# A change to a kernel

A Trainium2 kernel in raw Bass. Each change is traced through the code before it is run; then its result is given, and at the end why.

## The inputs

From the reference program:

~~~python
D_MODEL = 1024
BATCH = 1
SEQ = 256
DEPTH = 1
HEAD_DIM = 64
RMS_EPS = 1e-6
NEG_INF = -1e30
ATTN_SCALE = HEAD_DIM ** -0.5
POOL_WIDTH = 512
POOL_GROUPS = 4
POOL_GROUP_DIM = POOL_WIDTH // POOL_GROUPS
POOL_WINDOWS = (2, 4, 8, 16)
SWA_Q_HEADS = 8
SWA_KV_HEADS = 2
SWA_GROUP = SWA_Q_HEADS // SWA_KV_HEADS
SWA_WINDOW = 128
SWA_BLOCK = 128
SWA_WIDTH = SWA_Q_HEADS * HEAD_DIM
SWA_KV_WIDTH = SWA_KV_HEADS * HEAD_DIM
MOBA_HEADS = 8
MOBA_BLOCK = 256
MOBA_TOPK = 3
MOBA_Q_CHUNK = 64
MOBA_WIDTH = MOBA_HEADS * HEAD_DIM
N_BRANCH = 3
IN_SIZES = (POOL_WIDTH, POOL_WIDTH,
            SWA_WIDTH, SWA_KV_WIDTH, SWA_KV_WIDTH, SWA_WIDTH,
            MOBA_WIDTH, MOBA_WIDTH, MOBA_WIDTH, MOBA_WIDTH,
            N_BRANCH * D_MODEL)
IN_WIDTH = sum(IN_SIZES)
N_FOX_HEADS = 8
N_SB_HEADS = 8
FOX_WIDTH = N_FOX_HEADS * HEAD_DIM
SB_WIDTH = N_SB_HEADS * HEAD_DIM
N_GROUPS = 4
EXPERTS_PER_GROUP = 4
N_EXPERTS = N_GROUPS * EXPERTS_PER_GROUP
TOP_K_EXPERTS = 2
N_MOD = 6
def setup_inputs(seed=0):
    out = dict(first_inputs(seed))
    for name, value in second_inputs(seed + 1).items():
        if name != "x":
            out[name + "_2"] = value
    return out
def setup_inputs(seed=0):
    import zlib
    import numpy as np
    out = dict(_drawn_inputs(seed))
    spreads = {}
    factors = {'sink_logits': 8.0,
     'ada_b_2': 3.33,
     'norm1_g_2': 8.0,
     'b_forget_2': 8.0,
     'norm2_g_2': 5.529,
     'router_group_b_2': 8.0,
     'router_expert_b_2': 8.0,
     'final_g_2': 2.802}
    for name, (base, spread) in spreads.items():
        noise = np.random.default_rng([zlib.crc32(name.encode()), seed]).standard_normal(out[name].shape)
        drawn = base * np.exp(spread * noise) if base else spread * noise
        out[name] = jnp.asarray(drawn.astype(out[name].dtype))
    for name, factor in factors.items():
        out[name] = (out[name] * factor).astype(out[name].dtype)
    return out
~~~

## The kernel

This version passes the check below. Parts that the changes do not touch are left out, as marked.

~~~python
from contextlib import ExitStack
import numpy as np
import concourse.bass as bass
from concourse import mybir
F32 = mybir.dt.float32
F32R = mybir.dt.float32r
I32 = mybir.dt.int32
ALU = mybir.AluOpType
ACT = mybir.ActivationFunctionType
X = mybir.AxisListType.X
LN_EXP, SILU_SET = "natural_log_exp_and_others", "silu_and_others"
P = 128
T = 256
TT = T // P
D = 1024
KD = D // P
HD = 64
W512 = 512
# ... lines 19 to 25 left out
SLOTS = 64
# ... lines 27 to 31 left out
SPLIT = 4
POOL_FROM = 1
FIRST = ("cv",)
PIECES = (1, 0, 2, 3)
ADA_EARLY = 8
IN1 = dict(ax=0, az=512, bq=1024, bkv=1536, bz=1792, cq=2304, ck=2816, cv=3328, cz=3840, gate=4352)
IN2 = dict(qa=0, ka=512, va=1024, fa=1536, qb=1544, kb=2056, vb=2568, gate=3080)
VEC = {}
# ... lines 40 to 42 left out
    VEC[_name] = slice(_at, _at + _n)
    _at += _n
N_VEC = _at
CON = {}
# ... lines 47 to 69 left out
def plan():
    steps = []
    unit = lambda *u: steps.append(("unit",) + u)
    def unit_and_heads(u, n):
        if n == 2:
            steps.append(("begin",) + u)
            heads(todo)
        unit(*u)
# ... lines 78 to 87 stand in the diff
        if ada_due:
            unit("mod", ada_due.pop(0))
        if ada and not mod_only:
# ... lines 91 to 106 left out
    for name in ("cz", "bz", "az", "ax", "cq", "ck"):
        unit("fm", name, 0)
        unit("fm", name, 1)
        if name in ("ax", "ck"):
            some_ada()
# ... lines 112 to 119 stand in the diff
    for n, (u, entering) in enumerate(seq):
        unit_and_heads(u, entering)
# ... lines 122 to 131 stand in the diff
            some_ada()
    assert not todo
    steps += [("sigmoid", 16), ("y_split", "b"), ("fa_split",), ("y_split_low", "b")]
# ... lines 135 to 173 left out
            some_ada()
    some_ada(mod_only=True)
    unit("fa",)
# ... lines 177 to 184 stand in the diff
           (("proj", "f", 0, 1), 1), (("proj", "f", 1, 0), 0), (("proj", "f", 1, 1), 0)]
    for u, n in seq:
        unit_and_heads(u, n)
# ... lines 188 to 218 left out
    split = []
    for s in steps:
        split += [c for c in chunk_of(s) if c[0] != "ada" and c not in split]
    places, before = [], {}
# ... lines 223 to 231 left out
    for m, (place, first_use) in enumerate(places):
        if split[m] == FIRST:
            continue
        for i, q in enumerate(PIECES):
            at = min([place + i * (first_use - place) // (2 * SPLIT)] + [p for p, _ in places[m + 1:m + 2]])
# ... lines 237 to 240 left out
    steps = [x for i, s in enumerate(steps) for x in before.get(i, []) + [s]]
# ... lines 242 to 277 left out
def last_reader(chunk, first=False):
# ... lines 279 to 288 left out
    return slots, loads, uses, sorted((at, s) for s, at in enumerate(free))
SLOTS_OF_CHUNKS, LOADS_OF_SLOT, DENSE_LOADS, SLOTS_LEFT = place_chunks()
# ... lines 291 to 302 left out
def two_block_kernel(nc, a, out):
# ... lines 304 to 308 left out
    with ExitStack() as ctx:
        def sb(name, shape, dt=F32):
            return ctx.enter_context(nc.sbuf_tensor(name, shape, dt))
        def sem(name):
            return ctx.enter_context(nc.semaphore(name))
        rounded = {}
        def two_names(name, shape):
            at = -(-nc.sbuf_base // 32) * 32
            t = sb(name, shape)
# ... lines 318 to 332 stand in the diff
        probT = attn[:, 2:4, :]
        stat = sb("stat", [P, 10, 9])
        hstat = sb("hstat", [P, 2, 12])
        mod = sb("mod", [P, 2 * N_MOD, 4])
        aff = sb("aff", [P, 2, KD])
        c_wide = sb("c_wide", [P, KD, 32])
# ... lines 339 to 345 stand in the diff
        xn = gate_tm[:, 0]
# ... lines 347 to 352 stand in the diff
        fm4 = lambda at: work[:, at:at + 1024].rearrange("p (n t) -> p n t", n=4)
        y_high = dict(c=fm4(0), b=fm4(1024), a=fm4(2048), f=fm4(0), s=fm4(1024))
        y_low = {br: mixed[:, i] for br, i in dict(c=0, b=1, a=2, f=0, s=1).items()}
# ... lines 356 to 359 left out
        qm, km, vm, qs = fm4(0), fm4(1024), tm2(2048), fm4(3072)
        kb2, vb2 = gates[:, 16:20, :], gates[:, 20:24, :].rearrange("p k t -> p (k t)").rearrange("p (t n) -> p t n", t=TT)
        kvs = work[:, 4096:4608]
        soft = mixed[:, 2, 0:3, :].rearrange("p k t -> p (k t)").rearrange("p (b n) -> p b n", b=2)
# ... lines 364 to 374 left out
        psum = ctx.enter_context(nc.psum_tensor("psum", [P, 8, W512], F32))
        bank = [psum[:, i, :] for i in range(8)]
        unit_bank, o_bank, score_bank, trans_bank = bank[0:3], bank[3], bank[4:6], bank[6:8]
        out_bank = bank[0:4]
        gu_bank, x_bank = bank[4:6], bank[6:8]
        cs = lambda name: con[:, CON[name]]
        ident, ones = cs("ident"), cs("ones")
        x_loaded = [sem(f"x_loaded{t}") for t in range(TT)]
        ident_loaded = sem("ident_loaded")
        con_loaded = sem("con_loaded")
# ... lines 385 to 416 left out
        scores_done = sem("scores_done")
        scores_masked = sem("scores_masked")
        max_ready = sem("max_ready")
        exp_done = sem("exp_done")
        probs_ready = sem("probs_ready")
        pt_done = sem("pt_done")
        stick_ready = sem("stick_ready")
        pt_evicted = sem("pt_evicted")
        o_done = sem("o_done")
        o_evicted = sem("o_evicted")
# ... lines 427 to 432 stand in the diff
        sel_ready = sem("sel_ready")
        rounds_ready = sem("rounds_ready")
        dve_chain = sem("dve_chain")
# ... lines 436 to 460 left out
        def evicted(u):
            return (act_evicted if evictor(u) == "act" else dve_evicted), evict_count(u)
# ... lines 463 to 505 left out
        def _(sp):
# ... lines 507 to 516 left out
            first = slot(FIRST).rearrange("p (k n) -> p k n", n=W512)
            for q in pieces(FIRST):
                rows = slice(q * KD // SPLIT, (q + 1) * KD // SPLIT)
                sp.dma_start(first[:, rows, :], chunk_source(FIRST)[:, rows, :]).then_inc(first_loaded[q], 16)
            for n, c in enumerate(CHUNKS):
# ... lines 522 to 525 left out
                at, last_use = SLOTS_OF_CHUNKS[n]
# ... lines 527 to 604 left out
        def _(pe):
# ... lines 606 to 621 left out
            def unit(n, u, halves):
# ... lines 623 to 690 left out
                elif kind == "proj":
                    _, br, t, half = u
# ... lines 693 to 698 left out
                elif kind == "mT":
                    _, blk, t, half = u
                    pe.wait_ge(*evicted(("proj", "a" if blk == 1 else "s", t, half)))
# ... lines 702 to 704 left out
                elif kind == "wout":
                    _, blk, t, half = u
                    w = parts(("wout", blk, half), W512)
                    pe.wait_ge(*evicted(("mT", blk, t, 1)))
# ... lines 709 to 712 left out
                elif kind == "FT":
                    pe.wait_ge(fox_ready, 1)
# ... lines 715 to 717 left out
                elif kind == "logit":
                    t = u[1]
                    for k in range(KD):
                        if k % 4 == 0:
                            pe.wait_ge(*evicted(("hT", 2, t, k // 4)))
# ... lines 723 to 735 left out
            def operands(h):
                if h < 8:
# ... lines 738 to 800 stand in the diff
                                        skip_group_check=True)
            rank_bank = (len(UNITS) - 1) % 3
            EARLY_RESIDUALS = [i for i in range(4) if i != rank_bank][-2:]
            n, begun = 0, False
            for s in STEPS:
                if s == ("unit", "rank"):
                    pe.wait_ge(o_evicted, 16)
                    pe.wait_ge(act_evicted, evict_count([u for u in UNITS if evictor(u) == "act"][-1]))
                    pe.wait_ge(*evicted(("logit", 1)))
# ... lines 810 to 911 left out
        def _(act_e):
            links = [0]
            def link(ins):
                links[0] += 1
                ins.then_inc(act_chain, 1)
                act_e.wait_ge(act_chain, links[0])
# ... lines 918 to 1005 left out
            def probs(h):
                s = score[:, h % 2, :]
                if h < 24:
                    st = hstat[:, h % 2, :]
                    act_e.wait_ge(max_ready, h + 1)
                    if 8 <= h < 16:
                        nc.scalar.activation(st[:, 4:6], st[:, 0:2], ACT.Exp, bias=vec[:, VEC["sink"]][:, h - 8:h - 7])
                    nc.scalar.activation(s[:, 0:P], s[:, 0:P], ACT.Exp, bias=st[:, 0:1], accum_out=st[:, 2:3])
                    nc.scalar.activation(s[:, P:384], s[:, P:384], ACT.Exp, bias=st[:, 1:2], accum_out=st[:, 3:4])\
                      .then_inc(exp_done, 1)
                else:
                    z = soft[:, h % 2, :]
                    act_e.wait_ge(scores_masked, h + 1)
                    if h >= 26:
                        act_e.wait_ge(pt_done, h - 1)
                    else:
                        act_e.wait_ge(unit_done, UNITS.index(("proj", "a", 1, 1)) + 1)
                    link(nc.scalar.activation(z, s, ACT.Abs))
                    link(nc.scalar.activation(z, z, ACT.Exp, scale=-1.0))
                    nc.scalar.activation(z, z, ACT.Ln, bias=1.0).then_inc(exp_done, 1)
# ... lines 1026 to 1032 stand in the diff
                else:
                    act_e.wait_ge(stick_ready, h - 23)
                    nc.scalar.activation(probT[:, h % 2, :], score[:, h % 2, :], ACT.Exp).then_inc(pt_evicted, 1)
            def sigmoid(first_tile):
                block = 2 if first_tile < 16 and gates_made[0] >= 3 else 1
                units = [u for u in UNITS if u[0] == "tm" and u[1] in [f"{'gh'[block - 1]}{first_tile // 4 + i}" for i in range(2)]]
# ... lines 1039 to 1045 left out
            def split(c, q):
# ... lines 1047 to 1054 left out
                nc.scalar.activation(as_rounded(high(c)[:, piece]), src[:, piece], ACT.Copy).then_inc(chunk_hi, 1)
            def y_split(br):
                if br == "a":
                    act_e.wait_ge(*evicted(("mix", 1)))
                act_e.wait_ge(o_evicted, dict(a=4, c=4, b=8, f=12, s=16)[br])
                nc.scalar.activation(as_rounded(y_high[br]), y_low[br], ACT.Copy).then_inc(y_hi, 1)
            def load_final_g(i):
                if i == 0:
# ... lines 1063 to 1069 stand in the diff
                act_e.wait_ge(small_loaded, 16 * 3)
                nc.scalar.activation(as_rounded(fa_hi[:, :, :]), fa_w[:, :, :], ACT.Copy).then_inc(fa_hi_ready, 1)
            def logf():
# ... lines 1073 to 1075 left out
                nc.scalar.activation(fox[:, 1, :], fox[:, 2, :], ACT.Ln, bias=1.0).then_inc(fox_log, 1)
            n = 0
            for s in STEPS:
                if s[0] == "unit":
                    unit(n, s[1:])
                    n += 1
                elif s[0] == "norm":
# ... lines 1083 to 1092 stand in the diff
                    act_e.wait_ge(group_shifted, 1)
                    nc.scalar.activation(rt[:, 100:140], rt[:, 100:140], ACT.Exp).then_inc(group_exp, 1)
            def xg_half(it):
# ... lines 1096 to 1105 left out
            with act_e.Fori(0, rounds) as r:
                with act_e.Fori(0, PAIRS) as pair:
                    it = r * PAIRS + pair
                    for e in range(2):
                        act_e.wait_ge(gu_done, it * 2 + e + 1)
                        nc.scalar.activation(sil[HD:P, e, :], gu_bank[e][0:HD, :], ACT.Silu).then_inc(silu_done, 1)
# ... lines 1112 to 1116 left out
                    for half in range(2):
# ... lines 1118 to 1123 left out
                        nc.scalar.activation(as_rounded(y_high_pair[:, cols]), y_pair[:, cols], ACT.Copy).then_inc(y_high_ready, 1)
# ... lines 1125 to 1127 left out
        def _(pool_e):
            for s in STEPS:
                if s[0] == "split" and not low_on_dve(*s[1:]):
                    _, c, q = s
# ... lines 1132 to 1136 left out
        def _(dve):
            v = nc.vector
            links = [0]
            def link(ins):
                links[0] += 1
                ins.then_inc(dve_chain, 1)
                dve.wait_ge(dve_chain, links[0])
            dve.wait_ge(c_exp, 1)
            link(v.tensor_scalar(c_tmp[:, 1, :], c_tmp[:, 0, :], 1.0, None, ALU.add))
            link(v.reciprocal(c_tmp[:, 0, :], c_tmp[:, 1, :]))
# ... lines 1147 to 1153 stand in the diff
                dve.wait_ge(half_sumsq_ready, HALF_NORMS.index((n, t)) + 1)
                v.tensor_scalar(s[:, 8:9], s[:, 6:7], 1.0 / D, EPS, ALU.mult, ALU.add).then_inc(half_mean_ready, 1)
            def norm(n, t):
# ... lines 1157 to 1163 left out
                v.tensor_scalar(s[:, 1:2], s[:, 0:1], 1.0 / D, eps, ALU.mult, ALU.add).then_inc(ms_ready, 1)
# ... lines 1165 to 1178 left out
                else:
# ... lines 1180 to 1186 left out
                    v.tensor_scalar(xn[:, t, :], x_res[:, t, :], rstd, None, ALU.mult).then_inc(xn_ready, 1)
            def unit(n, u):
# ... lines 1189 to 1202 left out
                if kind == "hT" and u[1] == 0:
                    _, _, t, half = u
                    rows, cols = slice(4 * half, 4 * half + 4), slice(t * P, (t + 1) * P)
                    last = v.tensor_tensor(as_rounded(hT_lo[:, rows, cols]), b.rearrange("p (k t) -> p k t", k=4),
                                           was_rounded(hT[:, rows, cols]), ALU.subtract)
                elif kind == "hT":
                    _, norm_i, t, half = u
# ... lines 1210 to 1220 left out
                    if norm_i == 1:
                        link(last)
                        rows = slice(4 * half, 4 * half + 4), slice(t * P, (t + 1) * P)
                        last = v.tensor_tensor(as_rounded(hT_lo[:, rows[0], rows[1]]), hT_lo[:, rows[0], rows[1]],
                                               was_rounded(hT[:, rows[0], rows[1]]), ALU.subtract)
                elif kind == "mT":
                    _, blk, t, half = u
# ... lines 1228 to 1242 left out
                elif kind == "mod":
                    c = u[1]
                    if c // 2 in (2, 5):
                        dve.wait_ge(gate_rows_loaded, 16)
                        row = gate_rows[:, c // 2 == 5, (c % 2) * W512:(c % 2 + 1) * W512]
# ... lines 1248 to 1251 left out
                elif kind == "proj":
                    _, br, t, half = u
                    place = dict(c=2, b=1, a=0, f=0, s=1)
                    at = lambda br: gate_tm[:, place[br], t, half * W512:(half + 1) * W512]
# ... lines 1256 to 1261 left out
                elif kind == "wout":
                    _, blk, t, half = u
# ... lines 1264 to 1266 left out
                    else:
                        dve.wait_ge(dve_evicted, evict_count(u) - 1)
                        link(v.tensor_tensor(tmp, b[:, :], gate_rows[:, 0, half * W512:(half + 1) * W512], ALU.mult))
                        last = v.tensor_tensor(x, x, tmp, ALU.add)
                elif kind == "logit":
# ... lines 1272 to 1278 stand in the diff
                    pos = rt[:, 300:336].rearrange("p (t e) -> p t e", t=TT)
                    sel = rt[:, 0:32].rearrange("p (t e) -> p t e", t=TT)
                    link(v.scalar_tensor_tensor(pos[:, :, 0:16], b[:, 0:32].rearrange("p (t e) -> p t e", t=TT), 1.0,
# ... lines 1282 to 1286 left out
            def pool():
                dve.wait_ge(*evicted(("fm", "ax", 1)))
# ... lines 1289 to 1302 left out
            def split_low(c, q):
# ... lines 1304 to 1307 left out
            def y_split_low(br):
                dve.wait_ge(y_hi, Y_SPLITS.index(br) + 1)
                v.tensor_tensor(as_rounded(y_low[br]), y_low[br], was_rounded(y_high[br]), ALU.subtract).then_inc(y_split_done, 1)
            def fa_split():
                dve.wait_ge(fa_hi_ready, 1)
                v.tensor_tensor(as_rounded(fa_w[:, :, :]), fa_w[:, :, :], was_rounded(fa_hi[:, :, :]), ALU.subtract).then_inc(fa_split_done, 1)
            def mods(i):
                c = (2, 8)[i]
                dve.wait_ge(*evicted(("mod", c + 1)))
# ... lines 1317 to 1329 stand in the diff
                    else:
                        dve.wait_ge(pt_evicted, h - 1)
                mask = cs("mask_causal" if h < 8 or 16 <= h < 24 else "mask_swa" if h < 16 else "mask_strict")
                if 16 <= h < 24:
                    v.scalar_tensor_tensor(s[:, 0:P], b[:, 0:P], foxT[:, 0, h - 16:h - 15], mask[:, 0:P], ALU.add, ALU.add)
                    v.scalar_tensor_tensor(s[:, P:384], b[:, P:384], foxT[:, 1, h - 16:h - 15], mask[:, P:384], ALU.add, ALU.add)\
# ... lines 1336 to 1374 stand in the diff
            def logf():
                dve.wait_ge(fox_log, 1)
# ... lines 1377 to 1382 stand in the diff
                more = rt[:, scratch:scratch + 16 * n].rearrange("p (n i j) -> p n i j", n=n, i=4)
                same = rt[:, scratch + 16 * n:scratch + 32 * n].rearrange("p (n i j) -> p n i j", n=n, i=4)
                tie = cs("tie").rearrange("p (i j) -> p i j", i=4).unsqueeze(1).to_broadcast([P, n, 4, 4])
                v.tensor_tensor(more, other, own, ALU.is_gt)
                link(v.tensor_tensor(same, other, own, ALU.is_equal))
                link(v.tensor_tensor(same, same, tie, ALU.mult))
# ... lines 1389 to 1395 stand in the diff
            def route():
                dve.wait_ge(*evicted(("logit", 1)))
                fours = TT + TT * 4
# ... lines 1399 to 1413 left out
                v.tensor_tensor(sel, two, top.unsqueeze(2).to_broadcast([P, 8, 4]), ALU.mult).then_inc(sel_ready, 1)
# ... lines 1415 to 1430 left out
            def slots():
                dve.wait_ge(*evicted(("rank",)))
# ... lines 1433 to 1438 left out
                v.tensor_scalar(n_rounds[:, :], r[:, 3:4], 1.0, None, ALU.add).then_inc(rounds_ready, 1)
# ... lines 1440 to 1442 left out
            def columns(ap, pair):
                return ap[:, :, bass.ds(pair * 2, 2)].unsqueeze(3).to_broadcast([P, TT, 2, SLOTS])
            n = 0
            for s in STEPS:
# ... lines 1447 to 1454 stand in the diff
                for k in range(4, KD):
                    last = v.tensor_scalar(xg[:, k, :], x_bank[1][:, (k - 4) * P:(k - 3) * P], aff[:, 1, k:k + 1],
                                           mod[:, 7, k - 4:k - 3], ALU.mult, ALU.add)
# ... lines 1458 to 1460 left out
            def combined(it, pair, first=False):
# ... lines 1462 to 1464 left out
                v.tensor_tensor(combine, onehot, columns(comb, pair), ALU.mult).then_inc(combine_ready, 1)
            def slots_turned(it, odd):
                dve.wait_ge(combT_done, it + 1)
                turned = x_bank[0][:, 0:T]
                for e in range(2):
                    v.tensor_reduce(weight[HD:P, e:e + 1], turned[e * SLOTS:(e + 1) * SLOTS, :], X, ALU.add)
                v.tensor_scalar(as_rounded(slotT[odd]), turned, 0.0, None, ALU.not_equal).then_inc(slotT_ready, 1)
# ... lines 1472 to 1477 left out
            v.tensor_copy(as_rounded(y_high_pair), y_pair).then_inc(y_high_ready, 2)
            dve.wait_ge(y_high_ready, 2)
            v.tensor_tensor(as_rounded(y_pair), y_pair, was_rounded(y_high_pair), ALU.subtract).then_inc(y_ready, 2)
            def expert_pair(it, pair, odd):
                dve.wait_ge(gather_done, it * 2 + 2)
                dve.wait_ge(combine_ready, it + 1)
                v.tensor_tensor(onehot, iota, columns(pos, pair + 1), ALU.is_equal).then_inc(onehot_ready, 1)
                combined(it + 1, pair + 1)
                for e in range(2):
                    dve.wait_ge(silu_done, it * 2 + e + 1)
                    v.scalar_tensor_tensor(act[e * SLOTS:(e + 1) * SLOTS, :], sil[HD:P, e, :], weight[HD:P, e:e + 1],
                                           gu_bank[e][HD:P, :], ALU.mult, ALU.mult).then_inc(act_ready, 1)
# ... lines 1490 to 1492 left out
                for e in range(2):
                    dve.wait_ge(down_done, it * 2 + e + 1)
                    rows = slice(e * SLOTS, (e + 1) * SLOTS)
# ... lines 1496 to 1505 left out
            with dve.Fori(0, rounds) as r:
# ... lines 1507 to 1510 left out
                v.tensor_scalar(pos, pos, -float(SLOTS), None, ALU.add).then_inc(pos_moved, 1)
                dve.wait_ge(pos_moved, r + 1)
            for t in range(TT):
                norm(4, t)
def by_partition(w):
    return np.ascontiguousarray(w.reshape(-1, P, w.shape[1]).transpose(1, 0, 2).reshape(P, -1))
# ... lines 1517 to 1530 stand in the diff
    else:
        w, at = ((inp["w_in"], IN1["gate"]) if c[0][0] == "g" else (inp["w_in_2"], IN2["gate"]))
        at += W512 * int(c[0][1])
    return w[0][:, at:at + W512]
def kernel(**inputs):
    import concourse.bacc as bacc
    from concourse.bass_utils import run_bass_kernel_spmd
    inp = {k: np.asarray(v) for k, v in inputs.items()}
    columns = lambda v: v.reshape(-1, P).T
    rows = lambda v: np.broadcast_to(v.reshape(1, -1), (P, v.size))
    forget = np.zeros((P, 1), np.float32)
    forget[0:8, 0] = inp["b_forget_2"][0]
# ... lines 1543 to 1549 stand in the diff
    arrays["chunks"] = np.stack([by_partition(chunk_weights(inp, c)) for c in WIDE_CHUNKS])
    arrays["w_bkv"] = by_partition(chunk_weights(inp, ("bkv",)))
    for n in ("expert_w_gate_2", "expert_w_up_2", "expert_w_down_2"):
# ... lines 1553 to 1567 left out
~~~

## The check

Each version is built for the chip and then run in the instruction-level simulator with its race detector on. The run must end, and the outputs must be finite and agree with the reference within bounds. A version can fail by a data race, a semaphore race, a deadlock, NaN or inf, wrong values, a read of memory that it has not written, or a refusal by the build. The simulator fills memory that was never written with NaN and refuses most reads of bytes that still belong to an earlier tile.

## Change 1, to the kernel above

~~~diff
--- before.py
+++ after.py
@@ -78,10 +78,14 @@
         heads(todo, min(n, 1))
     def heads(todo, n=1):
         for _ in range(n):
-            h = todo.pop(0)
-            for kind, g in (("S", h), ("T", h - 1), ("V", h - 2)):
-                if first <= g < last:
-                    steps.append((kind, g))
+            steps.extend(todo.pop(0))
+    def pairs_of_heads(first):
+        turns = [[("S", first), ("P", first)], []]
+        for p in range(first, first + 8):
+            more = p + 1 < first + 8
+            turns.append([("S", p + 1)] * more + [("T", p)] + [("P", p + 1)] * more)
+            turns.append([("V", p)])
+        return turns
     ada = list(range(2 * N_MOD))
     ada_due = []
     def some_ada(mod_only=False):
@@ -112,8 +116,7 @@
         if name == "ax":
             steps.append(("pool",))
     steps.append(("load_final_g", 0))
-    first, last = 0, 16
-    todo = list(range(0, 18))
+    todo = pairs_of_heads(0)
     seq = [(("fm", "bq", 0), 1), (("fm", "bq", 1), 1), (("bkv",), 1), (("mix", 0), 0), (("mix", 1), 0)]
     seq += [(("tm", f"g{i}", t), 2 if (i, t) in ((2, 0), (3, 0), (0, 0)) else 1) for i in (4, 5, 2, 3, 0, 1) for t in range(TT)]
     low_due = None
@@ -122,10 +125,10 @@
         if low_due:
             steps.append(("y_split_low", low_due))
             low_due = None
-        if n == 10:
+        if n == 11:
             steps.append(("y_split", "c"))
             low_due = "c"
-        if n == 11:
+        if n == 12:
             steps.append(("y_split", "a"))
             low_due = "a"
         if u in (("bkv",), ("tm", "g5", 1), ("tm", "g3", 1)):
@@ -177,8 +180,7 @@
     steps.append(("logf",))
     unit("fm", "qb", 0)
     unit("FT",)
-    first, last = 16, 32
-    todo = list(range(16, 34))
+    todo = pairs_of_heads(8)
     seq = [(("fm", "qb", 1), 1), (("fm", "kb", 0), 1), (("fm", "kb", 1), 2), (("tm", "h0", 0), 1),
            (("tm", "h0", 1), 2), (("tm", "h1", 0), 1), (("tm", "h1", 1), 2), (("tm", "h2", 0), 1),
            (("tm", "h2", 1), 2), (("tm", "h3", 0), 1), (("tm", "h3", 1), 2), (("proj", "f", 0, 0), 1),
@@ -318,15 +320,15 @@
             rounded[name] = nc.alloc_sbuf_tensor_at(name + "_rounded", shape, F32R, offset=at)
             return t
         shared = dict(hT=[P, KD, T], work=[P, 6656], mixed=[P, 3, 4, T],
-                      gates=[P, 24, T], fa_w=[P, KD, 8], fa_hi=[P, KD, 8], x_res=[P, TT, D])
+                      gates=[P, 24, T], fa_w=[P, KD, 8], fa_hi=[P, KD, 8], x_res=[P, TT, D],
+                      sig=[P, 2, W512], fox_pick=[40, 8])
         ring = [two_names(f"ring{i}", [P, CHUNK]) for i in range(RING + 2)]
-        hT, work, mixed, gates, fa_w, fa_hi, x_res = (two_names(n, shape) for n, shape in shared.items())
+        hT, work, mixed, gates, fa_w, fa_hi, x_res, sig, fox_pick = (two_names(n, shape) for n, shape in shared.items())
         as_rounded = lambda ap: bass.AP(rounded[ap.tensor.name], ap.offset, ap.ap)
         was_rounded = lambda ap: as_rounded(ap).bitcast(F32)
         con = sb("con", [P, N_CON])
         vec = sb("vec", [P, N_VEC])
         gate_rows = sb("gate_rows", [P, 2, D])
-        sig = sb("sig", [P, 2, W512])
         ada_acc = sb("ada_acc", [P, W512])
         attn = sb("attn", [P, 4, 384])
         score = attn[:, 0:2, :]
@@ -339,7 +341,6 @@
         c_tmp = sb("c_tmp", [P, 2, KD])
         pw = sb("pw", [P, 4, P])
         rt_w = sb("rt_w", [P, KD, 20])
-        fox_neg_ident = sb("fox_neg_ident", [8, 8])
         foxT = sb("foxT", [P, TT, 8])
         n_rounds = sb("n_rounds", [P, 1], I32)
         gate_tm = gates[:, :, :].rearrange("p k t -> p (k t)").rearrange("p (b t f) -> p b t f", b=3, t=TT)
@@ -347,6 +348,7 @@
         fin_g = sig[:, :, :].rearrange("p h n -> p (h n)")
         norm_rows = fin_g
         fox = sig[0:8, :, :].rearrange("p h n -> p (h n)").rearrange("p (r t) -> p r t", r=4)
+        fox_split = sig[0:40, 0, 0:384]
         tmp = attn[:, :, :].rearrange("p b n -> p (b n)")[:, D:D + W512]
         junk = attn[:, :, :].rearrange("p b n -> p (b n)")[:, 0:D]
         hT_lo = work[:, 4608:6656].rearrange("p (k t) -> p k t", k=KD)
@@ -427,6 +429,7 @@
         fox_abs = sem("fox_abs")
         fox_log = sem("fox_log")
         fox_ready = sem("fox_ready")
+        fox_split_done = sem("fox_split_done")
         mods_ready = sem("mods_ready")
         group_shifted = sem("group_shifted")
         group_exp = sem("group_exp")
@@ -738,63 +741,71 @@
                     lo = HD * (h % 2)
                     return qm[lo:lo + HD, h // 2], km[lo:lo + HD, h // 2], [vm[:, t, h * HD:(h + 1) * HD] for t in range(TT)]
                 if h < 16:
-                    g = (h - 8) // 4
-                    lo = HD * g
-                    return (qs[lo:lo + HD, (h - 8) % 4], kvs[lo:lo + HD, 0:T],
-                            [kvs[:, T + t * P + g * HD:T + t * P + (g + 1) * HD] for t in range(TT)])
+                    lo = HD * (h % 2)
+                    return (qs[lo:lo + HD, (h - 8) // 2], kvs[lo:lo + HD, 0:T],
+                            [kvs[:, T + t * P + lo:T + t * P + lo + HD] for t in range(TT)])
                 i = h % 8
                 lo = HD * (i % 2)
                 q, k, v = (qm, km, vm) if h < 24 else (qs, kb2, vb2)
                 return q[lo:lo + HD, i // 2], k[lo:lo + HD, i // 2], [v[:, t, i * HD:(i + 1) * HD] for t in range(TT)]
-            def wait_operands(h):
-                if h in (0, 8, 16, 24):
+            def wait_operands(p):
+                if p % 4 == 0:
                     for u in ((("fm", "cq", 1), ("fm", "ck", 1)), (("fm", "bq", 1), ("bkv",)),
-                              (("fm", "qa", 1), ("fm", "ka", 1), ("FT",)), (("fm", "qb", 1), ("fm", "kb", 1)))[h // 8]:
+                              (("fm", "qa", 1), ("fm", "ka", 1), ("FT",)), (("fm", "qb", 1), ("fm", "kb", 1)))[p // 4]:
                         pe.wait_ge(*evicted(u))
-            def scores(h):
-                wait_operands(h)
-                if h >= 2:
-                    pe.wait_ge(scores_masked, h - 1)
-                b = score_bank[h % 2]
-                q, k, _ = operands(h)
-                if h < 24:
-                    fox_head = 16 <= h
+                if p == 8:
+                    pe.wait_ge(fox_split_done, 1)
+            def scores(p):
+                wait_operands(p)
+                if p:
+                    pe.wait_ge(scores_masked, 2 * p)
+                pair = [(score_bank[h % 2],) + operands(h)[0:2] for h in (2 * p, 2 * p + 1)]
+                if p < 12:
+                    fox_pair = 8 <= p
+                    if fox_pair:
+                        for h in (2 * p, 2 * p + 1):
+                            nc.tensor.matmul(score_bank[h % 2][:, 0:384],
+                                             as_rounded(fox_pick[:, h - 16:h - 15]).to_broadcast([40, P]),
+                                             as_rounded(fox_split), start=True, stop=False, skip_group_check=True)
                     for t, (lo, n) in enumerate(((0, P), (P, T))):
-                        last = nc.tensor.matmul(b[:, lo:lo + n], q[:, t * P:(t + 1) * P], k[:, 0:n],
-                                                start=True, stop=not fox_head)
-                        if fox_head:
-                            row = fox_neg_ident[:, h - 16:h - 15].to_broadcast([8, P])
-                            last = nc.tensor.matmul(b[:, lo:lo + n], row, fox[:, 2, 0:n], start=False, stop=True)
+                        for b, q, k in pair:
+                            last = nc.tensor.matmul(b[:, lo:lo + n], q[:, t * P:(t + 1) * P], k[:, 0:n],
+                                                    start=not fox_pair, stop=True, skip_group_check=True)
                 else:
-                    nc.tensor.matmul(b[:, 0:T], k[:, 0:P], q[:, 0:T], start=True, stop=True)
-                    last = nc.tensor.matmul(b[:, T:T + P], k[:, P:T], q[:, P:T], start=True, stop=True)
+                    for b, q, k in pair:
+                        nc.tensor.matmul(b[:, 0:T], k[:, 0:P], q[:, 0:T], start=True, stop=True)
+                    for b, q, k in pair:
+                        last = nc.tensor.matmul(b[:, T:T + P], k[:, P:T], q[:, P:T], start=True, stop=True)
                 last.then_inc(scores_done, 1)
-            def turn(h):
-                b = trans_bank[h % 2]
-                if h >= 2:
-                    pe.wait_ge(pt_evicted, h - 1)
-                pe.wait_ge(probs_ready, h + 1)
-                if h < 24:
-                    for j in range(3):
-                        last = nc.tensor.transpose(b[:, j * P:(j + 1) * P], score[:, h % 2, j * P:(j + 1) * P], ident)
-                else:
-                    nc.tensor.matmul(b[:, 0:384], cs("suffix"), soft[:, h % 2, :], start=True, stop=False,
+            def turn(p):
+                for h in (2 * p, 2 * p + 1):
+                    b = trans_bank[h % 2]
+                    if p:
+                        pe.wait_ge(pt_evicted, h - 1)
+                    pe.wait_ge(probs_ready, h + 1)
+                    if p < 12:
+                        for j in range(3):
+                            last = nc.tensor.transpose(b[:, j * P:(j + 1) * P], score[:, h % 2, j * P:(j + 1) * P], ident)
+                    else:
+                        nc.tensor.matmul(b[:, 0:384], cs("suffix"), soft[:, h % 2, :], start=True, stop=False,
+                                         skip_group_check=True)
+                        last = nc.tensor.matmul(b[:, P:T], ones[:, 0:P], soft[:, h % 2, T:T + P], start=False, stop=True,
+                                                skip_group_check=True)
+                    last.then_inc(pt_done, 1)
+            def values(p):
+                if p % 4 == 0:
+                    pe.wait_ge(*evicted((("tm", "cv", 1), ("bkv",), ("tm", "va", 1), ("tm", "vb", 1))[p // 4]))
+                if p:
+                    pe.wait_ge(o_evicted, p)
+                pe.wait_ge(pt_evicted, 2 * p + 2)
+                pair = [(h % 2, o_bank[HD * (h % 2):HD * (h % 2) + HD, :], operands(h)[2]) for h in (2 * p, 2 * p + 1)]
+                for at, o, v in pair:
+                    nc.tensor.matmul(o[:, 0:T], v[0], probT[:, at, 0:T], start=True, stop=False,
                                      skip_group_check=True)
-                    last = nc.tensor.matmul(b[:, P:T], ones[:, 0:P], soft[:, h % 2, T:T + P], start=False, stop=True,
+                for at, o, v in pair:
+                    last = nc.tensor.matmul(o[:, P:T], v[1], probT[:, at, T:T + P], start=False, stop=True,
                                             skip_group_check=True)
-                last.then_inc(pt_done, 1)
-            def values(h):
-                if h in (0, 8, 16, 24):
-                    pe.wait_ge(*evicted((("tm", "cv", 1), ("bkv",), ("tm", "va", 1), ("tm", "vb", 1))[h // 8]))
-                if h % 2 == 0 and h >= 2:
-                    pe.wait_ge(o_evicted, h // 2)
-                pe.wait_ge(pt_evicted, h + 1)
-                _, _, v = operands(h)
-                o = o_bank[HD * (h % 2):HD * (h % 2) + HD, :]
-                nc.tensor.matmul(o[:, 0:T], v[0], probT[:, h % 2, 0:T], start=True, stop=False,
-                                 skip_group_check=True)
-                nc.tensor.matmul(o[:, P:T], v[1], probT[:, h % 2, T:T + P], start=False, stop=True,
-                                 skip_group_check=True).then_inc(o_done, 1)
+                last.then_inc(o_done, 1)
             def residual(n):
                 t, half = n // 2, n % 2
                 return nc.tensor.matmul(out_bank[n], ident, x_res[:, t, half * W512:(half + 1) * W512], start=True, stop=True,
@@ -1026,7 +1037,7 @@
             def turned(h):
                 act_e.wait_ge(pt_done, h + 1)
                 if h >= 2:
-                    act_e.wait_ge(o_done, h - 1)
+                    act_e.wait_ge(o_done, h // 2)
                 if h < 24:
                     nc.scalar.activation(probT[:, h % 2, :], trans_bank[h % 2][:, 0:384], ACT.Copy)\
                       .then_inc(pt_evicted, 1)
@@ -1063,7 +1074,7 @@
                     act_e.wait_ge(*evicted(SILU_UNITS[-1]))
                     act_e.dma_start(fin_g, a["fin1"]).then_inc(fin1_loaded, 16)
                 else:
-                    act_e.wait_ge(scores_done, 24)
+                    act_e.wait_ge(scores_done, 12)
                     act_e.wait_ge(scores_masked, 24)
                     act_e.dma_start(fin_g, a["fin2"]).then_inc(fin2_loaded, 16)
             def fa_split():
@@ -1083,10 +1094,12 @@
                     norm(s[1], s[2])
                 elif s[0] in ("norm_half", "sigmoid", "split", "y_split", "fa_split", "load_final_g"):
                     dict(norm_half=norm_half, load_final_g=load_final_g, sigmoid=sigmoid, split=split, y_split=y_split, fa_split=fa_split)[s[0]](*s[1:])
-                elif s[0] == "S":
-                    probs(s[1])
+                elif s[0] == "P":
+                    probs(2 * s[1])
+                    probs(2 * s[1] + 1)
                 elif s[0] == "T":
-                    turned(s[1])
+                    turned(2 * s[1])
+                    turned(2 * s[1] + 1)
                 elif s[0] == "logf":
                     logf()
                 elif s[0] == "route":
@@ -1147,7 +1160,7 @@
             link(v.memset(c_wide[:, :, :], 0.0))
             v.tensor_tensor(c_wide[:, :, 0], c_tmp[:, 0, :], vec[:, VEC["c"]], ALU.mult).then_inc(c_ready, 1)
             dve.wait_ge(ident_loaded, 16)
-            v.tensor_scalar(fox_neg_ident[:, :], ident[0:8, 0:8], -1.0, None, ALU.mult)
+            v.scalar_tensor_tensor(as_rounded(fox_pick[:, :]), ident[0:40, 0:8], -1.0, ident[0:40, 32:40], ALU.mult, ALU.subtract)
             norms_on_xn = [0]
             def norm_half(n, t):
                 s = stat[:, NORMS.index((n, t)), :]
@@ -1272,7 +1285,7 @@
                     t = u[1]
                     rb = vec[:, VEC["router_b"]]
                     if t == 0:
-                        dve.wait_ge(o_done, 32)
+                        dve.wait_ge(o_done, 16)
                     v.tensor_tensor(rt[:, 32 + 4 * t:36 + 4 * t], b[:, 0:4], rb[:, 0:4], ALU.add)
                     last = v.tensor_tensor(rt[:, 40 + 16 * t:56 + 16 * t], b[:, 4:20], rb[:, 4:20], ALU.add)
                 elif kind == "rank":
@@ -1317,13 +1330,9 @@
                 g = vec[:, VEC["norm1_g" if i == 0 else "norm2_g"]]
                 v.scalar_tensor_tensor(aff[:, i, :], mod[:, c:c + 2, :].rearrange("p c j -> p (c j)"), 1.0, g,
                                        ALU.add, ALU.mult).then_inc(mods_ready, 1)
-            def probs(h):
+            def masked(h):
                 s = score[:, h % 2, :]
-                st = hstat[:, h % 2, :]
                 b = score_bank[h % 2]
-                dve.wait_ge(scores_done, h + 1)
-                if h == 0:
-                    dve.wait_ge(con_loaded, 16)
                 if h >= 2:
                     if h - 2 < 24:
                         dve.wait_ge(pt_done, h - 1)
@@ -1336,39 +1345,49 @@
                      .then_inc(scores_masked, 1)
                 else:
                     v.tensor_tensor(s, b[:, 0:384], mask, ALU.add).then_inc(scores_masked, 1)
-                dve.wait_ge(scores_masked, h + 1)
-                if h < 24:
-                    ins = v.tensor_reduce(st[:, 0:1], s[:, 0:P], X, ALU.max, negate=True)
-                    ins = v.tensor_reduce(st[:, 1:2], s[:, P:384], X, ALU.max, negate=True)
-                    if 8 <= h < 16:
-                        link(ins)
-                        link(v.tensor_scalar(st[:, 8:9], vec[:, VEC["sink"]][:, h - 8:h - 7], -1.0, None, ALU.mult))
-                        ins = v.tensor_scalar(st[:, 0:2], st[:, 0:2], st[:, 8:9], None, ALU.min)
-                    ins.then_inc(max_ready, 1)
+            def probs(p):
+                dve.wait_ge(scores_done, p + 1)
+                if p == 0:
+                    dve.wait_ge(con_loaded, 16)
+                pair = (2 * p, 2 * p + 1)
+                for h in pair:
+                    masked(h)
+                for h in pair:
+                    s, st = score[:, h % 2, :], hstat[:, h % 2, :]
+                    dve.wait_ge(scores_masked, h + 1)
+                    if h < 24:
+                        ins = v.tensor_reduce(st[:, 0:1], s[:, 0:P], X, ALU.max, negate=True)
+                        ins = v.tensor_reduce(st[:, 1:2], s[:, P:384], X, ALU.max, negate=True)
+                        if 8 <= h < 16:
+                            link(ins)
+                            link(v.tensor_scalar(st[:, 8:9], vec[:, VEC["sink"]][:, h - 8:h - 7], -1.0, None, ALU.mult))
+                            ins = v.tensor_scalar(st[:, 0:2], st[:, 0:2], st[:, 8:9], None, ALU.min)
+                        ins.then_inc(max_ready, 1)
+                for h in pair:
+                    s, st = score[:, h % 2, :], hstat[:, h % 2, :]
                     dve.wait_ge(exp_done, h + 1)
-                    if 8 <= h < 16:
-                        link(v.tensor_tensor(st[:, 2:4], st[:, 2:4], st[:, 4:6], ALU.add))
-                    link(v.reciprocal(st[:, 6:8], st[:, 2:4]))
-                    v.tensor_scalar(s[:, 0:P], s[:, 0:P], st[:, 6:7], None, ALU.mult)
-                    v.tensor_scalar(s[:, P:384], s[:, P:384], st[:, 7:8], None, ALU.mult).then_inc(probs_ready, 1)
-                else:
-                    dve.wait_ge(exp_done, h + 1)
-                    z = soft[:, h % 2, :]
-                    v.scalar_tensor_tensor(z, s, 0.0, z, ALU.max, ALU.add).then_inc(probs_ready, 1)
-            def turned(h):
-                if h >= 24:
-                    dve.wait_ge(pt_done, h + 1)
-                    s = score[:, h % 2, :]
-                    v.tensor_tensor(s, s, trans_bank[h % 2][:, 0:384], ALU.subtract).then_inc(stick_ready, 1)
-            def outputs(h):
-                if h % 2 == 0:
-                    return
-                dve.wait_ge(o_done, h + 1)
-                mixer = (0, 1, 0, 1)[h // 8]
-                y = mixed[:, mixer, (h % 8) // 2, :]
-                if h < 16:
-                    if h in (1, 9):
-                        dve.wait_ge(*evicted(("fm", "cz" if h == 1 else "bz", 1)))
+                    if h < 24:
+                        if 8 <= h < 16:
+                            link(v.tensor_tensor(st[:, 2:4], st[:, 2:4], st[:, 4:6], ALU.add))
+                        link(v.reciprocal(st[:, 6:8], st[:, 2:4]))
+                        v.tensor_scalar(s[:, 0:P], s[:, 0:P], st[:, 6:7], None, ALU.mult)
+                        v.tensor_scalar(s[:, P:384], s[:, P:384], st[:, 7:8], None, ALU.mult).then_inc(probs_ready, 1)
+                    else:
+                        z = soft[:, h % 2, :]
+                        v.scalar_tensor_tensor(z, s, 0.0, z, ALU.max, ALU.add).then_inc(probs_ready, 1)
+            def turned(p):
+                for h in (2 * p, 2 * p + 1):
+                    if h >= 24:
+                        dve.wait_ge(pt_done, h + 1)
+                        s = score[:, h % 2, :]
+                        v.tensor_tensor(s, s, trans_bank[h % 2][:, 0:384], ALU.subtract).then_inc(stick_ready, 1)
+            def outputs(p):
+                dve.wait_ge(o_done, p + 1)
+                mixer = (0, 1, 0, 1)[p // 4]
+                y = mixed[:, mixer, p % 4, :]
+                if p < 8:
+                    if p in (0, 4):
+                        dve.wait_ge(*evicted(("fm", "cz" if p == 0 else "bz", 1)))
                     v.tensor_tensor(y, o_bank[:, 0:T], y, ALU.mult).then_inc(o_evicted, 1)
                 else:
                     v.tensor_copy(y, o_bank[:, 0:T]).then_inc(o_evicted, 1)
@@ -1377,6 +1396,15 @@
                 link(v.scalar_tensor_tensor(fox[:, 3, :], fox[:, 0, :], 0.0, fox[:, 1, :], ALU.min, ALU.subtract))
                 v.tensor_tensor_scan(fox[:, 2, :], ones[0:8, 0:1].to_broadcast([8, T]), fox[:, 3, :], 0.0, ALU.mult, ALU.add)\
                  .then_inc(fox_ready, 1)
+                zeros = cs("mask_causal")[0:40, P:T].unsqueeze(1).to_broadcast([40, 3, P])
+                link(v.tensor_copy(as_rounded(fox_split).rearrange("p (a b) -> p a b", a=3), zeros))
+                dve.wait_ge(fox_ready, 1)
+                high_at, low_at = fox_split[0:8], fox_split[32:40]
+                v.tensor_copy(as_rounded(high_at[:, 0:P]), fox[:, 2, 0:P])
+                link(v.tensor_copy(as_rounded(high_at[:, P:384]), fox[:, 2, :]))
+                v.tensor_tensor(as_rounded(low_at[:, 0:P]), fox[:, 2, 0:P], was_rounded(high_at[:, 0:P]), ALU.subtract)
+                v.tensor_tensor(as_rounded(low_at[:, P:384]), fox[:, 2, :], was_rounded(high_at[:, P:384]), ALU.subtract)\
+                 .then_inc(fox_split_done, 1)
             def ranks(dst, logits, n, scratch):
                 other = logits.unsqueeze(2).to_broadcast([P, n, 4, 4])
                 own = logits.unsqueeze(3).to_broadcast([P, n, 4, 4])
@@ -1389,7 +1417,7 @@
                 link(v.tensor_tensor(more, more, same, ALU.add))
                 link(v.tensor_reduce(dst, more, X, ALU.add))
             def zero():
-                dve.wait_ge(o_done, 32)
+                dve.wait_ge(o_done, 16)
                 v.memset(y_pair, 0.0).then_inc(gated_ready, 2)
                 link(v.memset(slotT[1], 0.0))
                 v.tensor_copy(as_rounded(slotT[1]), slotT[1]).then_inc(slotT_ready, 1)
@@ -1447,8 +1475,8 @@
                 if s[0] == "unit":
                     unit(n, s[1:])
                     n += 1
-                elif s[0] not in ("begin", "split", "y_split", "sigmoid", "load_final_g"):
-                    dict(norm_half=norm_half, split_low=split_low, y_split_low=y_split_low, fa_split=fa_split, norm=norm, S=probs, T=turned, V=outputs, pool=pool, mods=mods, logf=logf,
+                elif s[0] not in ("begin", "S", "split", "y_split", "sigmoid", "load_final_g"):
+                    dict(norm_half=norm_half, split_low=split_low, y_split_low=y_split_low, fa_split=fa_split, norm=norm, P=probs, T=turned, V=outputs, pool=pool, mods=mods, logf=logf,
                          zero=zero, route=route, slots=slots)[s[0]](*s[1:])
             def xg_half(it):
                 dve.wait_ge(gather_done, it * 2 + 2)
@@ -1517,14 +1545,16 @@
 def chunk_weights(inp, c):
     if c[0] == "ada":
         w, at = inp["ada_w_2"], c[1] * W512
+    elif c == ("proj", "b"):
+        return inp["w_proj_b"][0].reshape(2, 4, HD, D).transpose(1, 0, 2, 3).reshape(W512, D)
     elif c[0] == "proj":
-        return inp[dict(a="w_proj_a", b="w_proj_b", c="w_proj_c", f="w_branch_fox_2", s="w_branch_sb_2")[c[1]]][0]
+        return inp[dict(a="w_proj_a", c="w_proj_c", f="w_branch_fox_2", s="w_branch_sb_2")[c[1]]][0]
     elif c[0] == "wout":
         w, at = inp[("w_out", "w_out_2")[c[1] - 1]], c[2] * W512
     elif c[0] == "bkv":
         return inp["w_in"][0][:, IN1["bkv"]:IN1["bkv"] + 256]
-    elif c[0] == "bq":
-        w = inp["w_in"][0][:, IN1["bq"]:IN1["bq"] + W512]
+    elif c[0] in ("bq", "bz"):
+        w = inp["w_in"][0][:, IN1[c[0]]:IN1[c[0]] + W512]
         return w.reshape(D, 2, 4, HD).transpose(0, 2, 1, 3).reshape(D, W512)
     elif c[0] in IN1 or c[0] in IN2:
         w, at = (inp["w_in"], IN1[c[0]]) if c[0] in IN1 else (inp["w_in_2"], IN2[c[0]])
@@ -1543,7 +1573,7 @@
     router_b = np.concatenate([inp["router_group_b_2"][0], inp["router_expert_b_2"][0]])
     vec = np.concatenate([np.full((P, 1), EPS, np.float32), columns(inp["norm_g"]), columns(inp["norm1_g_2"]), columns(inp["norm2_g_2"]),
                           columns(inp["c_2"]), columns(inp["pool_scale"]), columns(inp["ada_b_2"]), forget,
-                          rows(inp["sink_logits"]), rows(router_b)], 1)
+                          rows(inp["sink_logits"].reshape(2, 4).T), rows(router_b)], 1)
     ada_b = inp["ada_b_2"].reshape(N_MOD, D)
     arrays = {n: np.ascontiguousarray(inp[n]) for n in ("x", "pool_w")}
     arrays["con"] = constants()
~~~

### Trace

1. The hunks in order.
- plan: `heads` pops turns from `pairs_of_heads`; new step "P"; `y_split` c and a move to n == 11, 12.
- `sig` and new `fox_pick` [40, 8] get rounded names; `fox_neg_ident` goes; `fox_split = sig[0:40, 0, 0:384]`; new semaphore `fox_split_done`.
- PE: `operands` for h 8..15; `scores`, `turn`, `values` work per pair; banks 4/5, 6/7, 3; `scores_done` and `o_done` count pairs.
- ACT: `o_done` wait h // 2, `scores_done` 12, P and T run two heads.
- DVE: `fox_pick` write, `o_done` 16, `masked`/`probs`/`turned`/`outputs` per pair, `logf` builds `fox_split`.
- Host: permutation of `w_proj_b`, `bz`, `sink_logits`.

2. Do the turns match the entering counts? `pairs_of_heads` gives 2 + 8 × 2 = 18 turns. Block 1 enters 3 + 12 + 3 = 18, block 2 enters 1+1+2+1+2+1+2+1+2+1+2+1+1 = 18, so `assert not todo` holds. In block 1 the pops are: n=0 turn 0, n=1 turn 1, n=2 turn 2, n=5 turn 3, n=6 turn 4, n=7 turns 5-6, n=8 turn 7, n=9 turns 8-9, n=10 turn 10. V(p) is turn 3+2p, so V3 is at n=9, before the `y_split` "c" wait `o_evicted` ≥ 4 at n=11. Lines 135 to 218 are mostly left out, so the place of `y_split` "f" against V11 (turn 9 of block 2) is not shown.

3. Semaphore counts. Order on PE: S(p+1), T(p), then V(p). `scores(p+1)` waits `scores_masked` ≥ 2p+2, given by DVE `masked` in P(p), which waits `scores_done` ≥ p+1. For p=0: S1 waits 2, T0 waits `probs_ready` 1, 2; DVE P0 needs `exp_done` 1, 2 from ACT P0, which needs only `max_ready`. DVE P1 `masked(2)` waits `pt_done` ≥ 1, given by T0. ACT T1 `turned(2)` waits `o_done` ≥ 1, which is V0, and V0 waits `pt_evicted` ≥ 2 from ACT T0. `values(p)` waits `o_evicted` ≥ p from `outputs(p-1)`. For p=12: `masked(26)` waits `pt_evicted` ≥ 25, which needs `stick_ready` 1 from DVE T12, and T12 precedes P13 in the turn. Totals: `scores_done` 16, `o_done` 16, `scores_done` 12 after pair 11. No cycle appears.

4. PSUM banks. The two heads of a pair read q and k from partitions 0-63 and 64-127, so they are different row tiles, and they write banks 4 and 5, never one bank. In `values` the two heads write partitions 0-63 and 64-127 of bank 3. The Trainium skill, "PSUM — Partial Sum Buffer", states that groups in different quadrants of one bank are independent, so the second `start=True` leaves the first group's bits alone. For fox pairs the first matmul starts columns 0:384 and later ones accumulate with `start=False`. That is one group per bank.

5. SWA indices. Kernel head i = h−8 uses `qs[lo.., i // 2]` with lo = 64·(i % 2). The `bq` columns are ordered (j, g, d), so this is original head 4·(i%2) + i//2, with KV group i%2, matching `kvs[lo:lo + HD]`. `sink.reshape(2, 4).T` at flat index 2j+g is sink[4g+j]. `bz` columns and `w_proj_b` rows take the same (j, g) order. These agree.

6. Does `fox_split` overlap live data? `fox` rows are 256 columns wide; `fox_split` covers columns 0:384, which is row 0 and the first half of row 1. Row 2 is columns 512:768, untouched. DVE's read of rows 0 and 1 is linked before the zero copy. ACT last wrote row 1 before `fox_log`, which DVE awaited. `zeros` is `mask_causal[0:40, P:T]`, the columns for query tile 1 against keys 0-127, all permitted by causality; lines 47 to 69 holding the values are left out. The zero copy is linked, `fox_ready` orders row 2, and the link on the second high copy precedes the subtractions. `load_final_g(1)` overwrites `sig` only after `scores_done` ≥ 12.

7. `fox_pick` values. −ident[p, j] − ident[p, 32+j] is −1 at p = j and p = 32+j, so the matmul gives −(high + low). Both inputs start at partition 0. PE reads it after `fox_split_done`, many DVE links later.

8. Are the operands of the two subtractions legal? `v.tensor_tensor(as_rounded(low_at[:, 0:P]), fox[:, 2, 0:P], was_rounded(high_at[:, 0:P]), ...)`: both inputs start at partition 0, the output at partition 32. The Trainium skill, "VectorE: DVE Perf Modes", says the back end compares the start partitions of the SBUF inputs; these are equal. The output start is a quadrant boundary, as in `weight[HD:P, e:e + 1]`.

9. Are the float32r names consistent? `sig` becomes a two-name tensor. The fox matmul reads `as_rounded(fox_split)`, 40 partitions × 384 columns. Under the rounded name these bytes are written by the zero copy over all 40 × 384, then by the high and low writes. `as_rounded(fox_pick)` is written whole by the `scalar_tensor_tensor`. So every byte read under a rounded name has a writer under that name. The simulator's ownership rule then concerns the plain name: after `logf`, columns 0:384 belong to the rounded name. Later readers under `sig`: the "FT" unit reads after `fox_ready` (lines 715 to 717 left out; `foxT` holds the cumulative row 2, outside 0:384), and `fin_g`/`norm_rows` is refilled by the `fin2` DMA under the plain name. ACT `sigmoid` lines 1039 to 1045 are left out, so any use of `sig` there is not shown.

10. The new float32r matmul: stationary `fox_pick[:, h-16:h-15].to_broadcast([40, P])`, K = 40, M = 128, moving N = 384 ≤ 512, both float32r, both from partition 0. It is followed in the same group by float32 matmuls with K = 64 from partition 0 or 64. For the odd head, bank 5 receives a write from rows 0-63 (fox) and then from row tile 64 (`q` at lo = 64). Sequence for h = 16, 17: fox→bank 4, fox→bank 5, rows 0-63→bank 4, rows 64-127→bank 5. The same skill page on PSUM warns that different row tiles may not access one bank at once and software must synchronise them. No wait lies between the fox matmul into bank 5 and the row-64 matmul into bank 5. The earlier code had the pair in the opposite order (row 64 with K = 64, then row 0 with K = 8) under different tile sizes; here K = 40 rounds to a 64-row tile, the same tiling mode as the score matmul, which is the case the page measured as colliding. One matmul on rows 0-63 stands between them, and it can overlap the row-64 one; matmuls complete in program order but their spans overlap. This is a possible bank conflict on bank 5.

11. Weighing. Counts, indices and named writes close in steps 2 to 9. The one open access is step 10: two row tiles of one tiling mode into bank 5 with no semaphore, first met at pair 8. Against it, the intervening matmul on rows 0-63 must wait for the array rows of the fox matmul, and the row-64 matmul starts after it in program order, which may separate the two bank-5 writes. The conflict is possible, not certain. The riskiest new access is that write, closed only by the interposed `b[:, lo:lo + n]` matmul into bank 4; a pass is forecast, with a PSUM conflict as the leading alternative.

Verdict before the run: it passes the check (chance of passing: 56 in 100).

### Result

The version failed with a data race.

~~~text
PsumBankConflict: PSUM bank conflict (core 0): PE WRITE(psum) and the earlier PE WRITE(psum) both use PSUM bank 5, partitions 0-31, and nothing orders them: the earlier instruction is PE instruction #2010 and engine PE is only synchronized with PE instructions through #1960. PSUM collision: two Tensor Engine matmuls from different row tiles (stationary operands at SBUF partitions 0 and 64, tiling mode 64x128) write the same PSUM bank quadrant (partitions 0-127 and 0-127) without ordering. The PE array runs different row tiles of one tiling mode concurrently; on trn2 this is NRT error 1004 (PSUM_COLLISION) at 4 or more fp32 columns per matmul and silently wrong sums at 1-2 columns.
Prior Instruction I-3054 :  PE Matmult out=[dt.float32@psum_set+2560:[[4096, 128], [1, 384]]] in=[dt.float32r@sig_rounded_63_set:[[1024, 40], [1, 384]], dt.float32r@fox_pick_rounded_64_set+1:[[8, 40], [0, 128]]] start_tensor_calc=True stop_tensor_calc=False tile_size=(64, 128) tile_position=(0, 0) 
Current Instruction I-3056 :  PE Matmult out=[dt.float32@psum_set+2560:[[4096, 128], [1, 128]]] in=[dt.float32@work_set+427008:[[6656, 64], [1, 128]], dt.float32@work_set+425984:[[6656, 64], [1, 128]]] start_tensor_calc=False stop_tensor_calc=True tile_size=(64, 128) tile_position=(64, 0) 
~~~

## Trying a fix

Step 10 found it: #2010 (I-3054) is the fox matmul, K = 40, tile (64, 128) at row 0 into bank 5; I-3056 is the odd head's score matmul at row 64. The repair puts the low part at partition 64, so K = 72 leaves the 64-row tiling mode.

~~~diff
--- before.py
+++ after.py
@@ -322,5 +322,5 @@
         shared = dict(hT=[P, KD, T], work=[P, 6656], mixed=[P, 3, 4, T],
                       gates=[P, 24, T], fa_w=[P, KD, 8], fa_hi=[P, KD, 8], x_res=[P, TT, D],
-                      sig=[P, 2, W512], fox_pick=[40, 8])
+                      sig=[P, 2, W512], fox_pick=[72, 8])
         ring = [two_names(f"ring{i}", [P, CHUNK]) for i in range(RING + 2)]
         hT, work, mixed, gates, fa_w, fa_hi, x_res, sig, fox_pick = (two_names(n, shape) for n, shape in shared.items())
@@ -349,5 +349,5 @@
         norm_rows = fin_g
         fox = sig[0:8, :, :].rearrange("p h n -> p (h n)").rearrange("p (r t) -> p r t", r=4)
-        fox_split = sig[0:40, 0, 0:384]
+        fox_split = sig[0:72, 0, 0:384]
         tmp = attn[:, :, :].rearrange("p b n -> p (b n)")[:, D:D + W512]
         junk = attn[:, :, :].rearrange("p b n -> p (b n)")[:, 0:D]
@@ -766,5 +766,5 @@
                         for h in (2 * p, 2 * p + 1):
                             nc.tensor.matmul(score_bank[h % 2][:, 0:384],
-                                             as_rounded(fox_pick[:, h - 16:h - 15]).to_broadcast([40, P]),
+                                             as_rounded(fox_pick[:, h - 16:h - 15]).to_broadcast([72, P]),
                                              as_rounded(fox_split), start=True, stop=False, skip_group_check=True)
                     for t, (lo, n) in enumerate(((0, P), (P, T))):
@@ -1161,5 +1161,5 @@
             v.tensor_tensor(c_wide[:, :, 0], c_tmp[:, 0, :], vec[:, VEC["c"]], ALU.mult).then_inc(c_ready, 1)
             dve.wait_ge(ident_loaded, 16)
-            v.scalar_tensor_tensor(as_rounded(fox_pick[:, :]), ident[0:40, 0:8], -1.0, ident[0:40, 32:40], ALU.mult, ALU.subtract)
+            v.scalar_tensor_tensor(as_rounded(fox_pick[:, :]), ident[0:72, 0:8], -1.0, ident[0:72, 64:72], ALU.mult, ALU.subtract)
             norms_on_xn = [0]
             def norm_half(n, t):
@@ -1397,8 +1397,8 @@
                 v.tensor_tensor_scan(fox[:, 2, :], ones[0:8, 0:1].to_broadcast([8, T]), fox[:, 3, :], 0.0, ALU.mult, ALU.add)\
                  .then_inc(fox_ready, 1)
-                zeros = cs("mask_causal")[0:40, P:T].unsqueeze(1).to_broadcast([40, 3, P])
+                zeros = cs("mask_causal")[0:72, P:T].unsqueeze(1).to_broadcast([72, 3, P])
                 link(v.tensor_copy(as_rounded(fox_split).rearrange("p (a b) -> p a b", a=3), zeros))
                 dve.wait_ge(fox_ready, 1)
-                high_at, low_at = fox_split[0:8], fox_split[32:40]
+                high_at, low_at = fox_split[0:8], fox_split[64:72]
                 v.tensor_copy(as_rounded(high_at[:, 0:P]), fox[:, 2, 0:P])
                 link(v.tensor_copy(as_rounded(high_at[:, P:384]), fox[:, 2, :]))
~~~

With K = 72 the fox matmul needs the whole 128-row tile, so no other row tile of its mode exists; afterwards bank 4 receives only row 0 and bank 5 only row 64. The zero copy covers 72 partitions and the picks give -1 at j and 64 + j. Bytes per partition do not grow. Partitions 40-71 of `sig` are newly overwritten, under the same ordering as 8-39. Later faults hidden behind pair 8 remain the main risk. Chance of passing: 84 in 100.

The patched version passed the check.

The run confirms that a fox matmul with K = 72 no longer conflicts with the row-64 score matmul, and that no later fault follows in the check; the patched version was not run on a chip. That nothing else in flight touches partitions 40-71 of `sig` when `logf` overwrites them rests on left-out lines, 1039 to 1045 among them, and on the passing run. The patch cures the fault and adds no wait. It gives up the 64-row tile of the fox matmul, which now takes the whole array. A wait between the fox loop and the score loop, on a semaphore that the fox matmul raises, would be another repair; it was not run.

## Why change 1 failed

The deciding rule is in the message: different row tiles of one tiling mode run concurrently, so their writes to one bank quadrant must be ordered. The earlier kernel also mixed rows 64 and 0 in bank 5, but its added matmul had K = 8, likely a different tiling mode. On trn2 the unordered writes are error 1004 at these widths, by the message.

The trace in hindsight. Step 10 found the fault exactly; step 11 then discounted it: "the intervening matmul on rows 0-63 must wait for the array rows of the fox matmul, and the row-64 matmul starts after it in program order, which may separate the two bank-5 writes." It assumed that queue order plus one interposed matmul orders two row tiles. The Trainium skill, "TensorE: Matmul & The Clock Gate", gives matmuls in different row groups starting about 4 ns apart and overlapping. The check counts only synchronisation as order between such tiles, and the printed `scores` has no `wait_ge` between the fox loop and the score loop. The conflict was therefore certain for the detector, not "possible", and the forecast should have been a data race.

The patched version keeps the issue order and still has no wait. It moves the low part to partition 64, which changes the tiling mode of the fox matmul: that matmul now takes array rows 64-127 as well and is no longer a separate row tile beside the row-64 one.

Step 2 also miscounts the pops of block 1: the units that enter two turns are `g2`, `g3` and `g0` at t = 0, that is n = 9, 11 and 13, so n = 7 pops turn 5 alone and V3 (turn 9) is at n = 10, not n = 9. That is still before the `y_split` at n = 11, so its conclusion holds.

To carry over. When a matmul is added to a bank that other matmuls write, in the same accumulation group or not, work out its row tile from the start partition and K rounded up to the tile size. If it shares a tiling mode with another writer of the same bank quadrant but starts in a different row tile, the two need a wait or an explicit drain between them, and queue order or an interposed matmul does not serve; another repair is to lay the operands out so that the two no longer differ in row tile within one mode.
